# A change to a kernel

A Trainium2 kernel in raw Bass. Each change is traced through the code before it is run; then its result is given, and at the end why.

## The inputs

From the reference program:

~~~python
D_MODEL = 1024
BATCH = 1
SEQ = 1024
DEPTH = 1
DEC_BATCH = 8
DEC_SEQ = 8
PAST_LEN = 4096
PAGE_SIZE = 128
N_META = 16
MLA_HEADS = 8
MLA_Q_RANK = 256
MLA_KV_RANK = 128
MLA_NOPE = 64
MLA_ROPE = 32
MLA_V = 64
MLA_WIDTH = MLA_HEADS * MLA_V
MLA_SCALE = (MLA_NOPE + MLA_ROPE) ** -0.5
ROPE_THETA = 10000.0
Q_BLOCK = 128
HG_HEADS = 4
HG_DK = 128
HG_DV = 128
HG_WIDTH = HG_HEADS * HG_DV
HG_CHUNK = 64
N_EXPERTS = 64
TOP_K = 8
D_EXPERT = 256
D_SHARED = 256
ROUTED_SCALE = 2.5
MOE_BLOCK = 128
NORM_EPS = 1e-6
ALPHA = (2.0 * DEPTH) ** 0.25
BETA = (8.0 * DEPTH) ** -0.25
IN_SPLITS = (MLA_Q_RANK, MLA_KV_RANK, MLA_ROPE, HG_HEADS * HG_DK, HG_HEADS * HG_DK,
             HG_WIDTH, HG_WIDTH, D_MODEL, D_MODEL)
D_IN = MLA_Q_RANK + MLA_KV_RANK + MLA_ROPE + 2 * HG_HEADS * HG_DK + 2 * HG_WIDTH + 2 * D_MODEL
kernel_name = 'hybrid_mla_hgrn2_moe_step'
~~~

The reference program's inputs, by name, type and shape:

~~~text
x_prompt: float32 [1, 1024, 1024]
x_sample: float32 [8, 8, 1024]
cache_mla_ckv: float32 [1, 320, 128, 128]
cache_mla_krope: float32 [1, 320, 128, 32]
state_hgrn: float32 [1, 8, 4, 128, 128]
page_table: int32 [8, 32]
meta_tokens: float32 [16, 1024]
hg_lb_logits: float32 [2, 512]
w_in: float32 [1, 1024, 4512]
q_norm: float32 [1, 256]
kv_norm: float32 [1, 128]
w_uq: float32 [1, 256, 768]
w_uk: float32 [1, 128, 8, 64]
w_uv: float32 [1, 128, 8, 64]
hg_norm: float32 [1, 128]
w_br_mla: float32 [1, 512, 1024]
w_br_hg: float32 [1, 512, 1024]
w_out: float32 [1, 1024, 1024]
ln1_g: float32 [1, 1024]
ln1_b: float32 [1, 1024]
router_w: float32 [1, 1024, 64]
router_bias: float32 [1, 64]
w_exp_gate: float32 [1, 64, 1024, 256]
w_exp_up: float32 [1, 64, 1024, 256]
w_exp_down: float32 [1, 64, 256, 1024]
w_sh_gate: float32 [1, 1024, 256]
w_sh_up: float32 [1, 1024, 256]
w_sh_down: float32 [1, 256, 1024]
ln2_g: float32 [1, 1024]
ln2_b: float32 [1, 1024]
~~~

## The kernel

This version passes the check below. Parts that the changes do not touch are left out, as marked.

~~~python
import concourse.bass as bass
from concourse import mybir
from contextlib import ExitStack
import numpy as np
F32 = mybir.dt.float32
F32R = mybir.dt.float32r
BF16 = mybir.dt.bfloat16
I32 = mybir.dt.int32
ALU = mybir.AluOpType
ACT = mybir.ActivationFunctionType
AX = mybir.AxisListType
DM, SEQ, N_META, SAMPLES, NEW, PAST, PAGE = 1024, 1024, 16, 8, 8, 4096, 128
HEADS, NOPE, ROPE, VDIM, QRANK, CKV = 8, 64, 32, 64, 256, 128
HGH, HGD = 4, 128
EXPERTS, TOPK, DEXP = 64, 8, 256
EPS = 1e-6
ALPHA = 2.0 ** 0.25
SCALE = (NOPE + ROPE) ** -0.5
ROUTED_SCALE = 2.5
NEG = -1e30
TP = N_META + SEQ
TS = SAMPLES * NEW
T = TP + TS
NT = -(-T // 128)
LAST = T - 128 * (NT - 1)
TAIL = TP - 128 * (NT - 1)
NCH = 3
CH = T // NCH
KD = DM // 128
C_Q, C_KV, C_KR = 0, QRANK, QRANK + CKV
C_HQ = C_KR + ROPE
C_HF = C_HQ + HGH * HGD
# ... lines 33 to 47 left out
        self.tensor, self.words, self.at = tensor, words, 0
    def take(self, *shape):
        n = int(np.prod(shape))
        v = self.tensor[:, self.at:self.at + n]
        self.at += n
        assert self.at <= self.words, (self.at, self.words)
        if len(shape) == 2:
            v = v.rearrange("p (a b) -> p a b", a=shape[0])
        if len(shape) == 3:
            v = v.rearrange("p (a b c) -> p a b c", a=shape[0], b=shape[1])
        if len(shape) == 4:
            v = v.rearrange("p (a b c d) -> p a b c d", a=shape[0], b=shape[1], c=shape[2])
        return v
class Steps:
    def __init__(self, eng, sem):
        self.eng, self.sem, self.n = eng, sem, 0
    def did(self, ins):
        ins.then_inc(self.sem, 1)
        self.n += 1
        return self.n
    def settle(self):
        self.eng.wait_ge(self.sem, self.n)
    def link(self, ins):
        self.did(ins)
        self.settle()
def stage_latents(nc, S, I, O):
    arena, PS = S.arena, S.psum
    mark = arena.at
    S.ones = arena.take(128)
    wcol = arena.take(3, KD, 128)
    wkr = arena.take(2, KD, ROPE)
    sq = arena.take(3, T)
    cosT, sinT = arena.take(T), arena.take(T)
# ... lines 81 to 92 stand in the diff
    consts, w_small, ones_ready = sem("l_consts"), sem("l_wsmall"), sem("l_ones")
    w_in = [sem("l_w0"), sem("l_w1"), sem("l_w2")]
    wkr_in = sem("l_wkr")
    group_full = sem("l_full")
# ... lines 97 to 114 stand in the diff
        return PS[:, 3 * (g % 2):3 * (g % 2) + NCH, 0:CH]
    def col3(v):
        return v.rearrange("p (n c) -> p n c", n=NCH)
    block = S.block()
    @block.sync
    def _(sp):
        for g in range(3):
# ... lines 122 to 143 stand in the diff
    @block.tensor
    def _(pe):
        def product(g, out, pairs):
            if g >= 2:
                pe.wait_ge(group_free[g % 2], g // 2)
            for n in range(NCH):
                if g == 0:
                    pe.wait_ge(x_in[n], 16)
                for j, (w, x) in enumerate(pairs):
                    ins = pe.matmul(out[:, n], w, x[:, CH * n:CH * (n + 1)], start=(j == 0), stop=(j == len(pairs) - 1))
            ins.then_inc(group_full, 1)
        for g, (kind, a) in enumerate(groups):
# ... lines 156 to 159 left out
            elif kind in ("kr", "krs"):
                pe.wait_ge(wkr_in, 16)
                product(g, out[0:ROPE], [(wkr[:, int(kind == "krs"), k], S.xT[:, k]) for k in range(KD)])
            elif kind == "nq":
                evacuated(pe, 0)
                evacuated(pe, 1)
                pe.wait_ge(ones_ready, 1)
                product(g, out, [(S.ones, sq[:, j]) for j in range(2)])
            elif kind == "nkv":
                evacuated(pe, 2)
# ... lines 170 to 177 stand in the diff
                product(g, out, [(wnope[:, j, 128 * a:128 * (a + 1)], cqT[:, j]) for j in range(2)])
            elif kind == "rope":
                product(g, out, [(wrope[:, j, 128 * a:128 * (a + 1)], cqT[:, j]) for j in range(2)])
# ... lines 181 to 190 stand in the diff
                pe.wait_ge(ukT_ready, 1)
            if q >= 2:
                pe.wait_ge(row_free, q - 1)
            src = S.ckvT if w == CKV else S.krT[0:ROPE]
            for i in range(first, first + n):
                ins = pe.transpose(PS[0:p, 6 + q % 2, w * (i - first):w * (i - first + 1)],
                                   src[:, 128 * i:128 * i + p], S.ident[0:w, 0:w])
            ins.then_inc(row_full, 1)
    @block.scalar
    def _(act):
        for g, (kind, a) in enumerate(groups):
            if kind not in on_act:
                continue
            act.wait_ge(group_full, g + 1)
            if kind == "cq":
                act.copy(col3(cqT[:, a]), bank3(g))
                act.activation(col3(sq[:, a]), bank3(g), ACT.Square).then_inc(group_free[g % 2], 1)
            elif kind == "ckv":
                act.copy(col3(S.ckvT), bank3(g))
                act.activation(col3(sq[:, 2]), bank3(g), ACT.Square).then_inc(group_free[g % 2], 1)
                for g in (nq, nq + 1):
# ... lines 212 to 222 stand in the diff
        dve.wait_ge(w_small, W_SMALL)
        def norm(g, n, dst, src, gain):
            if n == CKV:
                dve.wait_ge(c_ready, 2)
            dve.tensor_scalar(col3(rstd), bank3(g), 1.0 / n, EPS, ALU.mult, ALU.add).then_inc(group_free[g % 2], 1)
            dve.wait_ge(rooted, 1 + int(n == CKV))
            own.link(dve.reciprocal(rstd, rstd))
            for d, s, w in zip(dst, src, gain):
                dve.scalar_tensor_tensor(d, s, w, rstd, ALU.mult, ALU.mult).then_inc(c_ready, 1)
        for g, (kind, a) in enumerate(groups):
            if kind in on_act:
                continue
            dve.wait_ge(group_full, g + 1)
            if kind == "kr":
                dve.tensor_tensor(col3(ra)[0:ROPE], bank3(g)[0:ROPE], col3(cosT)[0:ROPE], ALU.mult).then_inc(group_free[g % 2], 1)
            elif kind == "krs":
                dve.tensor_tensor(col3(rb)[0:ROPE], bank3(g)[0:ROPE], col3(sinT)[0:ROPE], ALU.mult).then_inc(group_free[g % 2], 1)
                evacuated(dve, g - 1)
                evacuated(dve, g)
                own.link(dve.tensor_tensor(S.krT[0:ROPE], ra[0:ROPE], rb[0:ROPE], ALU.add))
            elif kind == "nq":
                norm(g, QRANK, [cqT[:, 0], cqT[:, 1]], [cqT[:, 0], cqT[:, 1]], [gq[:, 0:1], gq[:, 1:2]])
# ... lines 245 to 258 stand in the diff
                            PS[0:p, 6 + q % 2, 0:w * n].rearrange("p (i c) -> p i c", c=w)).then_inc(row_free, 1)
    S.close(block)
    arena.at = mark
def stage_prompt_attention(nc, S, I, O):
# ... lines 263 to 452 stand in the diff
    arena, PS, sem = S.arena, S.psum, S.sem
    mark = arena.at
    GROUPS = PAST // 512
    PAIRS, HB = SAMPLES // 2, GROUPS // 2
    STEPS = 2 * PAIRS
    REST = LAST
    past_c = arena.take(2, 2 * GROUPS, 4 * CKV)
    past_r = arena.take(2, 2 * GROUPS, 4 * ROPE)
    probs = arena.take(2, 512 * HB)
    kT, krT = arena.take(2 * HB, 512), arena.take(2, 512)
    pT = arena.take(HB, 512)
# ... lines 464 to 468 left out
    NM, LS, W = arena.take(PAIRS, 3), arena.take(PAIRS, 3), arena.take(PAIRS, 3)
# ... lines 470 to 472 left out
    pages, eighth, index = (arena.take(2 * SAMPLES).bitcast(I32) for _ in range(3))
    smask, tmask = kT.rearrange("p a b -> p (a b)")[:, 0:PAIRS * REST], kT.rearrange("p a b -> p (a b)")[:, 512:512 + TAIL]
    index_ready, consts, pages_in, bf_ready, qr_ready = (sem("s_" + n) for n in ("index", "consts", "pages", "bf", "qr"))
# ... lines 476 to 478 left out
    sc_full, g_maxed, maxed, exp_done, pv_done, o_moved = (sem("s_" + n) for n in ("scf", "gm", "mx", "ex", "pv", "om"))
    turned, copied_act, copied_dve = sem("s_turn"), sem("s_cpa"), sem("s_cpd")
    pair_max, pair_w, pair_ready, m_full, m_done, own_s = (sem("s_" + n) for n in ("pm", "pw", "pr", "mf", "md", "own"))
    number, engine_of = {}, {}
    def unit(name, engine):
        number[name], engine_of[name] = len(number), engine
# ... lines 485 to 502 left out
    def bank(name):
        return 4 + number[name] % 3
    def await_copy(eng, name):
        done = sum(1 for other, n in number.items() if n <= number[name] and engine_of[other] == engine_of[name])
        eng.wait_ge(copied_act if engine_of[name] == "A" else copied_dve, done)
    def await_bank(eng, name):
        if number[name] >= 3:
            await_copy(eng, next(other for other, n in number.items() if n == number[name] - 3))
    def take_unit(eng, copy, name, dst, src):
        eng.wait_ge(turned, number[name] + 1)
        copy(dst, src).then_inc(copied_act if engine_of[name] == "A" else copied_dve, 1)
    def take_keys(eng, copy, k, j):
        if j < 2:
            take_unit(eng, copy, ("kr", k, j), krT[:, j], PS[:, bank(("kr", k, j))])
        else:
            name = ("kc", k, (j - 2) // 2, j % 2)
            take_unit(eng, copy, name, kT[:, j - 2], PS[:, bank(name)])
    def take_probs(eng, copy, k, y):
        take_unit(eng, copy, ("p", k, y), pT[:, y], PS[:, bank(("p", k, y))])
# ... lines 522 to 529 left out
    def _(pool):
# ... lines 531 to 545 left out
        for y in range(HB):
            pool.tensor_copy(qr4[ROPE * y:ROPE * (y + 1)], S.qs_r[0:ROPE]).then_inc(qr_ready, 1)
# ... lines 548 to 552 left out
    def _(pe):
        def turn_keys(k):
            n, hf, s = k // 2, k % 2, (k // 2) % 2
            pe.wait_ge(past_in[s][hf], 64 * (n // 2 + 1))
            for e in range(2):
                name = ("kr", k, e)
                await_bank(pe, name)
# ... lines 560 to 571 left out
        def scores(k):
            n = k // 2
            if k:
                pe.wait_ge(exp_done, HB * k)
            for e in range(2):
                await_copy(pe, ("kr", k, e))
            for e in range(2):
                for y in range(HB):
                    pe.matmul(PS[64 * e:64 * (e + 1), y], qr4[ROPE * y:ROPE * (y + 1), n, 64 * e:64 * (e + 1)],
                              krT[ROPE * y:ROPE * (y + 1), e], start=True, stop=False, skip_group_check=True)
            for y in range(HB):
                for e in range(2):
                    await_copy(pe, ("kc", k, y, e))
                for e in range(2):
                    ins = pe.matmul(PS[64 * e:64 * (e + 1), y], S.qs_c[:, n, 64 * e:64 * (e + 1)], kT[:, 2 * y + e],
                                    start=False, stop=True, skip_group_check=True)
                ins.then_inc(sc_full, 1)
        def turn_probs(k):
            for y in range(HB):
                name = ("p", k, y)
                pe.wait_ge(exp_done, HB * k + y + 1)
                await_bank(pe, name)
                for r in range(4):
                    ins = pe.transpose(PS[:, bank(name), 128 * r:128 * (r + 1)], probs[:, k % 2, 512 * y + 128 * r:512 * y + 128 * (r + 1)], S.ident)
                ins.then_inc(turned, 1)
        def values(k):
            n, hf, s = k // 2, k % 2, (k // 2) % 2
            if k:
                pe.wait_ge(o_moved, k)
            else:
                pe.wait_ge(tail_moved, 1)
            for y in range(HB):
                await_copy(pe, ("p", k, y))
                for r in range(4):
                    for e in range(2):
                        ins = pe.matmul(PS[64 * e:64 * (e + 1), 7, 0:CKV], pT[:, y, 128 * r + 64 * e:128 * r + 64 * (e + 1)],
                                        past_c[:, s, e * GROUPS + HB * hf + y, CKV * r:CKV * (r + 1)],
                                        start=(y == 0 and r == 0), stop=(y == HB - 1 and r == 3), skip_group_check=True)
            ins.then_inc(pv_done, 1)
# ... lines 611 to 676 left out
    def _(act):
        act.wait_ge(tail_maxed, 1)
        act.activation(probs[:, 0, 0:1024 + TAIL], PS[:, 0:3].rearrange("p b c -> p (b c)")[:, 0:1024 + TAIL], ACT.Exp, bias=tail_nm,
                       accum_out=tail_sum).then_inc(tail_exp, 1)
# ... lines 681 to 690 left out
        def exps(k, y):
            if y == 0:
                act.wait_ge(maxed, k + 1)
            act.activation(probs[:, k % 2, 512 * y:512 * (y + 1)], PS[:, y], ACT.Exp, bias=NM[:, k // 2, k % 2:k % 2 + 1],
                           accum_out=esum[:, k, y:y + 1]).then_inc(exp_done, 1)
# ... lines 696 to 724 left out
        own = Steps(dve, own_s)
# ... lines 726 to 798 left out
    arena.at = mark
def stage_recurrence_inputs(nc, S, I, O):
    arena, PS, sem = S.arena, S.psum, S.sem
# ... lines 802 to 807 left out
    group_full, group_free, lb_ready, exp_ready, own_s = sem("h_full"), [sem("h_free0"), sem("h_free1")], sem("h_lb"), sem("h_exp"), sem("h_own")
    row_full, row_free, sig_ready = sem("h_rf"), [sem("h_re0"), sem("h_re1")], sem("h_sig")
    def bank3(g):
        return PS[:, 3 * (g % 2):3 * (g % 2) + NCH, 0:CH]
    def col3(v):
        return v.rearrange("p (n c) -> p n c", n=NCH)
# ... lines 814 to 868 left out
        own = Steps(dve, own_s)
# ... lines 870 to 888 left out
    arena.at = mark
def stage_recurrence(nc, S, I, O):
    arena, PS, sem = S.arena, S.psum, S.sem
# ... lines 892 to 895 left out
    Q, K, A = arena.take(2, HGH * 128), arena.take(2, HGH * 128), arena.take(2, HGH * 128)
    TL = [arena.take(2, HGH * (128 >> l)) for l in range(LV + 1)]
# ... lines 898 to 915 left out
    kr_full, kr_copied, o_full, u_full, s_ready = sem("r_krf"), sem("r_krc"), sem("r_of"), sem("r_uf"), sem("r_sr")
    squared, ms_ready, rooted, rinv_ready, hg_ready, t_full, t_copied = (sem("r_" + x) for x in ("sq", "ms", "rt", "ri", "hg", "tf", "tc"))
# ... lines 918 to 942 left out
        def level(b, done, wait, n=128):
# ... lines 944 to 1053 left out
        own = Steps(dve, partial)
        def take_level(b, l, full, n=128, only=None):
# ... lines 1056 to 1089 left out
        def new_state(st, bank, tot, u, last=True):
# ... lines 1091 to 1141 left out
    arena.at = mark
def stage_merge(nc, S, I, O):
    arena, PS, sem = S.arena, S.psum, S.sem
# ... lines 1145 to 1151 left out
    S.wout_in = sem("m_wout")
    U = 2 * NCH
# ... lines 1154 to 1202 left out
    arena.at = mark
def stage_route(nc, S, I, O):
    arena, PS, sem = S.arena, S.psum, S.sem
# ... lines 1206 to 1208 left out
    S.w_shared = S.branches[:, 4 * DM:4 * DM + 2 * KD * DEXP].rearrange("p (j k n) -> p j k n", j=2, k=KD)
    shared_in = sem("o_sh")
    wr = arena.take(KD, EXPERTS)
    bias, eoff, one, pid = arena.take(EXPERTS), arena.take(EXPERTS), arena.take(EXPERTS), arena.take(1)
# ... lines 1213 to 1215 left out
    sums = arena.take(2, 2)
# ... lines 1217 to 1222 left out
    before, before_b = arena.take(128), arena.take(64).bitcast(BF16)
# ... lines 1224 to 1227 left out
    w_in, c_in, bf_ready = sem("o_w"), sem("o_c"), sem("o_bf")
    x_in, x1_out = [sem("o_x0"), sem("o_x1")], sem("o_out")
    mix_full, sum_ready, var_ready, rooted, x1_ready = sem("o_mix"), sem("o_sum"), sem("o_var"), sem("o_root"), sem("o_x1r")
    t_full, t_copied = sem("o_tf"), [sem("o_tc0"), sem("o_tc1")]
    logit_full, score_ready, sel_ready, place_full, entry_ready, scattered = (sem("o_" + n) for n in ("lf", "sr", "sl", "pf", "er", "sc"))
    scattered = [scattered, sem("o_sc1")]
    own_s, count_full, cols_ready, tab_full = sem("o_own"), sem("o_cf"), sem("o_cr"), sem("o_tabf")
# ... lines 1235 to 1238 left out
        for dst, name in ((gb[:, 0], "ln1_g"), (gb[:, 1], "ln1_b"), (bias, "router_bias"), (eoff, "c_eoff"), (pid, "c_pid"),
                          (token, "c_token"), (before, "c_before"), (evens[0:1], "c_evens"), (S.blocks_i[0:1, :, 0:EXPERTS], "c_main")):
# ... lines 1241 to 1273 left out
        def turn(i):
            r = rows(i)
            pe.wait_ge(x1_ready, i + 1)
            for g in range(2):
                if i:
                    pe.wait_ge(t_copied[g], i)
                for k in range(4):
                    ins = pe.transpose(PS[:, 4 + g, 128 * k:128 * k + r], S.x1[0:r, i, 512 * g + 128 * k:512 * g + 128 * (k + 1)], S.ident[0:r, 0:r])
                ins.then_inc(t_full, 1)
# ... lines 1283 to 1333 left out
    def copy_back(eng, g, i, copy):
        eng.wait_ge(t_full, 2 * i + g + 1)
        copy(S.xT[:, 4 * g:4 * g + 4, 128 * i:128 * i + rows(i)],
             PS[:, 4 + g].rearrange("p (k t) -> p k t", k=4)[:, :, 0:rows(i)]).then_inc(t_copied[g], 1)
# ... lines 1338 to 1354 left out
        own = Steps(dve, own_s)
# ... lines 1356 to 1433 left out
    arena.at = mark
def stage_shared(nc, S, I, O):
    arena, PS, sem = S.arena, S.psum, S.sem
# ... lines 1437 to 1442 left out
    wd_in, full, gate_free = sem("d_wd"), sem("d_full"), sem("d_free")
    sig_ready, h_own, h_ready, row_full, y_ready, y_out = (sem("d_" + n) for n in ("sg", "ho", "hr", "rf", "yr", "yo"))
    y_out = [y_out, sem("d_yo1"), sem("d_yo2")]
    def bank3(g):
        return PS[:, 3 * (g % 2):3 * (g % 2) + NCH, 0:CH]
    def col3(v):
        return v.rearrange("p (n c) -> p n c", n=NCH)
# ... lines 1450 to 1509 left out
    arena.at = mark
def stage_experts(nc, S, I, O):
    arena, split, PS, sem = S.arena, S.split, S.psum, S.sem
# ... lines 1513 to 1532 left out
    HI, LO = 0, 1
# ... lines 1534 to 1542 left out
    def _(sp):
# ... lines 1544 to 1551 left out
        def weights(s, j, e):
            name = ("w_exp_gate", "w_exp_up", "w_exp_down")[j]
            src = I[name][bass.ds(e, 1)].rearrange("a p n -> p (a n)")
# ... lines 1555 to 1562 left out
        with sp.Fori(0, last) as it:
            first = [first_slot(2 * it + s) for s in range(4)]
# ... lines 1565 to 1614 left out
    def _(pe):
        last = last_pair(pe)
        def turn(s, turn_, r, first=False):
            n = 2 * turn_ + s
            hf, g = r // 2, r % 2
            if r == 0:
                pe.wait_ge(xg_in[s], 32 * (turn_ + 1))
            if not (first and r < 2):
                pe.wait_ge(xr_parted[g], 2 * n + hf)
            for k in range(4):
                ins = pe.transpose(PS[:, g, HALF * k:HALF * (k + 1)], xg[0:HALF, s, hf, 512 * g + 128 * k:512 * g + 128 * (k + 1)],
                                   S.ident[0:HALF, 0:HALF])
            ins.then_inc(xr_full, 1)
# ... lines 1628 to 1784 left out
    arena.at = mark
def stage_out(nc, S, I, O):
    arena, PS, sem = S.arena, S.psum, S.sem
# ... lines 1788 to 1792 left out
    gb_in, var_ready, rooted, scaled, done, out, own_s = (sem("z_" + n) for n in ("gb", "vr", "rt", "sc", "dn", "out", "own"))
# ... lines 1794 to 1796 left out
    def _(sp):
# ... lines 1798 to 1801 left out
        for i in range(NT):
            sp.wait_ge(done, i + 1)
            if i == 0:
                sp.dma_start(O[0][0, 0:128 - N_META], y[N_META:128, 0]).then_inc(out, 16)
            elif i < NT - 1:
                sp.dma_start(O[0][0, 128 * i - N_META:128 * (i + 1) - N_META], y[:, i]).then_inc(out, 16)
            else:
                sp.dma_start(O[0][0, SEQ - TAIL:SEQ], y[0:TAIL, i]).then_inc(out, 16)
                sp.dma_start(O[1].rearrange("s n d -> (s n) d"), y[TAIL:LAST, i]).then_inc(out, 16)
        sp.wait_ge(out, 16 * (NT + 1))
    @block.scalar
    def _(act):
# ... lines 1814 to 1817 left out
        for i in range(NT):
# ... lines 1819 to 1822 left out
            act.activation(y[0:r, i], y[0:r, i], ACT.Identity, scale=mv[0:r, i, 2:3], bias=mv[0:r, i, 3:4]).then_inc(normed, 1)
    @block.gpsimd
    def _(pool):
        pool.wait_ge(gb_in, 32)
        for i in range(NT):
            r = rows(i)
            pool.wait_ge(scaled, i + 1)
            pool.tensor_tensor(y[0:r, i], y[0:r, i], gb[0:r, 1], ALU.add).then_inc(done, 1)
    @block.vector
    def _(dve):
        own = Steps(dve, own_s)
        def moments(i):
# ... lines 1835 to 1839 left out
            dve.tensor_scalar(mv[0:r, i, 1:2], mv[0:r, i, 1:2], EPS, None, ALU.add).then_inc(var_ready, 1)
# ... lines 1841 to 1858 left out
    arena.at = mark
class State:
# ... lines 1861 to 1863 left out
        self.parts = ctx.enter_context(ExitStack())
        self.big = self.parts.enter_context(nc.sbuf_tensor("big", [128, ARENA], F32))
        self.psum = ctx.enter_context(nc.psum_tensor("banks", [128, 8, 512], F32))
        self.arena = Arena(self.big, ARENA)
        self.sems = []
    def sem(self, name):
        self.sems.append(self.nc.alloc_semaphore(name))
        return self.sems[-1]
# ... lines 1872 to 1875 left out
        self.arena = Arena(self.big, ARENA - SPLIT)
# ... lines 1877 to 1888 left out
def build(nc, I, O):
    with ExitStack() as ctx:
        S = State(nc, ctx)
        a = S.arena
        S.ident = S.base.take(128)
        S.ident_b = S.base.take(64).bitcast(BF16)
        S.blocks_i = S.base.take(2, 2 * EXPERTS).bitcast(I32)
        S.pairs_i = S.base.take(1).bitcast(I32)
        S.xT = a.take(KD, T)
        branches = a.at
        S.mlaT = a.take(4, T)
        attention = a.at
        S.wuv = a.take(HEADS * VDIM)
        S.ckvT, S.krT = a.take(T), a.take(T)
        S.ckv_rows = a.take(NT, CKV)
# ... lines 1904 to 1911 stand in the diff
        stage_sample_attention(nc, S, I, O)
        S.recycle()
        a.at = attention
        S.hq = a.take(HGH, T)
        recurrence = a.at
        S.branches = S.big[:, branches:recurrence]
        S.hf = a.take(HGH, T)
        S.hrows = a.take(NT, 1024)
        S.gain_b = a.take(512)
        stage_recurrence_inputs(nc, S, I, O)
        stage_recurrence(nc, S, I, O)
        a.at = recurrence
        S.table = nc.dram_tensor("slot_table", [SLOTS, 2], I32).ap()
        S.x1_dram = nc.dram_tensor("x1_rows", [T + CAP, DM], F32).ap()
        S.y_dram = nc.dram_tensor("y_rows", [T + CAP, DM], F32).ap()
        S.x1 = a.take(NT, DM)
        kept = a.at
        S.merged = a.take(KD, T)
        S.wout = a.take(KD, DM)
# ... lines 1931 to 1933 left out
        a.at = kept
# ... lines 1935 to 1972 left out
OUTS = [(1, SEQ, DM), (SAMPLES, NEW, DM), (1, 1, TP, CKV), (1, 1, TP, ROPE), (1, 1, HGH, HGD, HGD),
        (1, SAMPLES, NEW, CKV), (1, SAMPLES, NEW, ROPE), (1, SAMPLES, HGH, HGD, HGD)]
def kernel(**inputs):
# ... lines 1976 to 1978 left out
    arrays, I = {}, {}
# ... lines 1980 to 1995 left out
    first = [C_Q, C_Q + 128, C_KV] + [c + 128 * h for h in range(HGH) for c in (C_HQ, C_HF)]
# ... lines 1997 to 2005 left out
    parts = [uq[:, :, 0:NOPE], uq[:, :, NOPE:], np.concatenate([uq[:, :, NOPE + h:], uq[:, :, NOPE:NOPE + h]], 2)]
# ... lines 2007 to 2015 left out
        I[name] = nc.dram_tensor(f"in_{name}", a.shape, mybir.dt.from_np(a.dtype), kind="ExternalInput").ap()
    O = [nc.dram_tensor(f"out_{i}", s, F32, kind="ExternalOutput").ap() for i, s in enumerate(OUTS)]
# ... lines 2018 to 2020 left out
~~~

## The check

Each version is built for the chip and then run in the instruction-level simulator with its race detector on. The run must end, and the outputs must be finite and agree with the reference within bounds. A version can fail by a data race, a semaphore race, a deadlock, NaN or inf, wrong values, a read of memory that it has not written, or a refusal by the build. The simulator fills memory that was never written with NaN and refuses most reads of bytes that still belong to an earlier tile. The race detector takes semaphore waits and drains, with what follows from them, as order. Queue order serves between TensorE's matmuls and transposes, except in the row-tile case below; on another engine it does not order a compute instruction's write after an earlier compute instruction's read, whatever the distance. It also counts as data races, when nothing orders them, two engines on one PSUM bank and 32-partition quadrant, reads included; two matmuls from different row tiles of one tiling mode into one bank and quadrant; and two Pool instructions in which different Q7 cores both read or both write the same 16 partitions, the cores being counted from each operand's start partition. A wait on an engine's compute instruction covers its earlier compute instructions. Most reads of SBUF or PSUM bytes last written under another tensor's name are refused, padding included.

## Change 1, to the kernel above

~~~diff
--- before.py
+++ after.py
@@ -81,12 +81,9 @@
     rstd = arena.take(T)
     cqT = arena.take(2, T)
     ra, rb = arena.take(T), arena.take(T)
-    qn = arena.take(2, T)
     wq = arena.take(2, HEADS * (NOPE + 2 * ROPE))
     wnope, wrope, wswap = (wq[:, :, HEADS * a:HEADS * b] for a, b in ((0, NOPE), (NOPE, NOPE + ROPE), (NOPE + ROPE, NOPE + 2 * ROPE)))
-    wuk = arena.take(HEADS * NOPE)
-    ukT = arena.take(4, 128)
-    krrow = arena.take(NT, ROPE)
+    ukT = arena.take(HEADS, 128)
     gq, gkv = arena.take(2), arena.take(1)
     sem = S.sem
     x_in = [sem(f"x_in{i}") for i in range(NCH)]
@@ -97,18 +94,18 @@
     group_free = [sem("l_free0"), sem("l_free1")]
     c_ready, rooted = sem("l_c"), sem("l_rooted")
     ukT_full, ukT_ready = sem("l_ukf"), sem("l_uk")
-    row_full, row_free, kv_out, dve_own = sem("l_rowf"), sem("l_rowe"), sem("l_out"), sem("l_dve")
+    row_full, row_free, dve_own = sem("l_rowf"), sem("l_rowe"), sem("l_dve")
     groups = [("cq", 0), ("cq", 1), ("ckv", 0), ("kr", 0), ("krs", 0), ("nq", 0), ("nkv", 0)]
     for p in range(4):
         groups += [("qn", p)]
         if p < 2:
             groups += [("rope", p), ("ropes", p)]
-        groups += [("lat", 2 * p), ("lat", 2 * p + 1)]
+    groups += [("lat", 0)]
     on_act = ("cq", "ckv", "qn", "lat")
-    W_SMALL = 16 * 6
+    W_SMALL = 16 * 7
     nq = groups.index(("nq", 0))
     row_banks = [(S.ckv_rows, CKV, 0, 4, 128), (S.ckv_rows, CKV, 4, 4, 128), (S.ckv_rows, CKV, 8, 1, LAST),
-                 (krrow, ROPE, 0, 8, 128), (krrow, ROPE, 8, 1, LAST)]
+                 (S.kr_rows, ROPE, 0, 8, 128), (S.kr_rows, ROPE, 8, 1, LAST)]
     def evacuated(eng, g):
         eng.wait_ge(group_free[g % 2], g // 2 + 1)
     def bank3(g):
@@ -122,22 +119,14 @@
             sp.dma_start(S.xT[:, :, CH * g:CH * (g + 1)], I["x_cols"][g]).then_inc(x_in[g], 16)
             sp.dma_start(wcol[:, g].rearrange("p k n -> p (k n)"), I["w_cols"][g]).then_inc(w_in[g], 16)
         sp.dma_start(S.ident, I["c_ident"]).then_inc(consts, 16)
-        sp.wait_ge(row_free, 5)
-        v = lambda o: o.rearrange("a b t c -> (a b t) c")
-        w = lambda o: o.rearrange("a s n c -> (a s n) c")
-        full = 128 * (NT - 1)
-        for dst, dsts, src in ((O[2], O[5], S.ckv_rows), (O[3], O[6], krrow)):
-            sp.dma_start(v(dst)[0:full].rearrange("(i p) c -> p i c", p=128), src[:, 0:NT - 1]).then_inc(kv_out, 16)
-            sp.dma_start(v(dst)[full:TP], src[0:TAIL, NT - 1]).then_inc(kv_out, 16)
-            sp.dma_start(w(dsts), src[TAIL:LAST, NT - 1]).then_inc(kv_out, 16)
-        sp.wait_ge(kv_out, 6 * 16)
     @block.gpsimd
     def _(pool):
         pool.dma_start(wkr.rearrange("p s k n -> p (s k n)"), I["w_kr"]).then_inc(wkr_in, 16)
         for dst, src in ((cosT, I["c_cos"]), (sinT, I["c_sin"]),
                          (gq, I["q_norm"][0].rearrange("(j p) -> p j", p=128)),
                          (gkv, I["kv_norm"].rearrange("a p -> p a")),
-                         (wuk, I["w_uk"][0].rearrange("c h n -> c (h n)")),
+                         (S.wuk, I["w_uk"][0].rearrange("c h n -> c (h n)")),
+                         (S.wuv, I["w_uv"][0].rearrange("c h v -> c (h v)")),
                          (wq.rearrange("p j n -> p (j n)"), I["w_uq"])):
             pool.dma_start(dst, src, allow_slow_non_contiguous=True).then_inc(w_small, 16)
         pool.memset(S.ones, 1.0).then_inc(ones_ready, 1)
@@ -170,8 +159,8 @@
                 product(g, out, [(S.ones, sq[:, 2])])
                 pe.wait_ge(w_small, W_SMALL)
                 pe.wait_ge(consts, 16)
-                for p in range(4):
-                    ins = pe.transpose(PS[:, 6, 128 * p:128 * (p + 1)], wuk[:, 128 * p:128 * (p + 1)], S.ident)
+                for h in range(HEADS):
+                    ins = pe.transpose(PS[0:NOPE, 6 + h // 4, 128 * (h % 4):128 * (h % 4 + 1)], S.wuk[:, NOPE * h:NOPE * (h + 1)], S.ident)
                 ins.then_inc(ukT_full, 1)
             elif kind == "qn":
                 pe.wait_ge(c_ready, 2)
@@ -181,10 +170,13 @@
             elif kind == "ropes":
                 product(g, out, [(wswap[:, j, 128 * a:128 * (a + 1)], cqT[:, j]) for j in range(2)])
             elif kind == "lat":
-                evacuated(pe, groups.index(("qn", a // 2)))
+                evacuated(pe, groups.index(("qn", 3)))
+                evacuated(pe, g - 2)
                 pe.wait_ge(ukT_ready, 1)
-                r = NOPE * (a % 2)
-                product(g, out, [(ukT[r:r + NOPE, a // 2], qn[r:r + NOPE, (a // 2) % 2])])
+                for h in range(HEADS):
+                    ins = pe.matmul(out[:, h // 4, LAST * (h % 4):LAST * (h % 4 + 1)], ukT[0:NOPE, h], S.qh[0:NOPE, h, T - LAST:T],
+                                    start=True, stop=True)
+                ins.then_inc(group_full, 1)
         pe.wait_ge(c_ready, 3)
         for q, (dst, w, first, n, p) in enumerate(row_banks):
             if q == 0:
@@ -212,11 +204,10 @@
                     evacuated(act, g)
                     act.activation(rstd, rstd, ACT.Sqrt).then_inc(rooted, 1)
             elif kind == "qn":
-                if a >= 2:
-                    act.wait_ge(group_full, groups.index(("lat", 2 * (a - 2) + 1)) + 1)
-                act.copy(col3(qn[:, a % 2]), bank3(g)).then_inc(group_free[g % 2], 1)
+                act.mul(col3(S.qh[0:NOPE, 2 * a]), bank3(g)[0:NOPE], SCALE)
+                act.mul(col3(S.qh[0:NOPE, 2 * a + 1]), bank3(g)[NOPE:2 * NOPE], SCALE).then_inc(group_free[g % 2], 1)
             elif kind == "lat":
-                act.mul(col3(S.qlat[:, a]), bank3(g), SCALE).then_inc(group_free[g % 2], 1)
+                act.copy(S.qlat.rearrange("p (b h) t -> p b (h t)", b=2), bank3(g)[:, 0:2, 0:4 * LAST]).then_inc(group_free[g % 2], 1)
     @block.vector
     def _(dve):
         own = Steps(dve, dve_own)
@@ -245,14 +236,17 @@
             elif kind == "nkv":
                 norm(g, CKV, [S.ckvT], [S.ckvT], [gkv[:, 0:1]])
                 dve.wait_ge(ukT_full, 1)
-                dve.tensor_copy(ukT.rearrange("p a b -> p (a b)"), PS[:, 6]).then_inc(ukT_ready, 1)
+                dve.tensor_copy(ukT[0:NOPE].rearrange("p a b -> p (a b)"), PS[0:NOPE, 6:8].rearrange("p a b -> p (a b)")).then_inc(ukT_ready, 1)
             elif kind == "rope":
                 dve.scalar_tensor_tensor(col3(ra), bank3(g), SCALE, col3(cosT), ALU.mult, ALU.mult).then_inc(group_free[g % 2], 1)
             elif kind == "ropes":
                 dve.scalar_tensor_tensor(col3(rb), bank3(g), SCALE, col3(sinT), ALU.mult, ALU.mult).then_inc(group_free[g % 2], 1)
                 evacuated(dve, g - 1)
                 evacuated(dve, g)
-                own.link(dve.tensor_tensor(S.qrope[:, a], ra, rb, ALU.add))
+                for j in range(4):
+                    r = slice(ROPE * j, ROPE * (j + 1))
+                    own.did(dve.tensor_tensor(S.qh[NOPE:NOPE + ROPE, 4 * a + j], ra[r], rb[r], ALU.add))
+                own.settle()
         for q, (dst, w, first, n, p) in enumerate(row_banks):
             dve.wait_ge(row_full, q + 1)
             dve.tensor_copy(dst[0:p, first:first + n],
@@ -263,190 +257,224 @@
     arena, PS, sem = S.arena, S.psum, S.sem
     mark = arena.at
     QT = NT - 1
-    krz = arena.take(4, T)
-    ql, qr = arena.take(2, 128 * QT), arena.take(2, 128 * QT)
-    probs = arena.take(2, 128 * QT)
-    probsT = arena.take(QT, 128)
-    oT = arena.take(128)
-    mla_rows = arena.take(QT, HEADS * VDIM)
-    sums, nmax, rinv = arena.take(4), arena.take(4), arena.take(4)
+    kh = arena.take(HEADS, 128 * QT)
+    vr = arena.take(QT, HEADS * VDIM)
+    probs = arena.take(4, 128 * QT)
+    pT = arena.take(4, 128 * QT)
     causal = arena.take(128)
     causal_b = arena.take(64).bitcast(BF16)
-    setup, wuv_in, krz_zero, krz_ready, bf_ready = sem("a_setup"), sem("a_wuv"), sem("a_krz0"), sem("a_krz"), sem("a_bf")
-    q_staged, s_full, max_ready, p_ready = sem("a_q"), sem("a_s"), sem("a_max"), sem("a_p")
-    lo_full, lo_copied, hi_full, hi_copied = sem("a_lof"), sem("a_loc"), sem("a_hif"), sem("a_hic")
-    o_full, o_copied, r_full, r_ready, rinv_ready = sem("a_of"), sem("a_oc"), sem("a_rf"), sem("a_rr"), sem("a_ri")
-    t_full, t_copied = sem("a_tf"), [sem("a_tc0"), sem("a_tc1")]
-    UNITS = [(s, i) for s in range(2) for i in range(QT)]
-    W = len(UNITS)
-    HI = QT - 4
-    def hi_count(it, w):
-        return 2 * HI * it + sum(1 for x in range(w + 1) if UNITS[x][1] >= 4)
+    UNITS = [(p, i, e) for p in range(HEADS // 2) for i in (7, 0, 6, 1, 5, 2, 4, 3) for e in range(2)]
+    U = len(UNITS)
+    sums, nmax = arena.take(U), arena.take(U)
+    setup, bf_ready, kr_ready, kv_out = sem("a_setup"), sem("a_bf"), sem("a_kr"), sem("a_out")
+    s_full, max_ready, exp_done, p_ready = sem("a_s"), sem("a_max"), sem("a_e"), sem("a_p")
+    staged, copied_act, copied_dve = sem("a_st"), sem("a_cpa"), sem("a_cpd")
+    o_full, o_copied, own_s, picked = sem("a_of"), sem("a_oc"), sem("a_own"), sem("a_pick")
+    K = NOPE + ROPE
+    at, last_in, waits_for, turn = [], [None] * 4, [], 0
+    for w, (p, i, e) in enumerate(UNITS):
+        n = 1 if i < 4 else 2
+        at.append(turn % 4)
+        waits_for.append(max((x for x in last_in[turn % 4:turn % 4 + n] if x is not None), default=None))
+        for b in range(n):
+            last_in[turn % 4 + b] = w
+        turn += n
+    number, engine_of = {}, {}
+    def unit(name, engine):
+        number[name], engine_of[name] = len(number), engine
+    def parts(w):
+        return range(2 if UNITS[w][1] >= 4 else 1)
+    unit(("k", 0, 0), "A")
+    unit(("k", 0, 1), "D")
+    for i in range(QT):
+        unit(("v", i), "DA"[i % 2])
+    for step in range(2, U + 2):
+        w = step - 2
+        for c in parts(w):
+            unit(("p", w, c), "A" if c == 0 else "DA"[w % 2])
+        if w % 16 == 8 and w + 8 < U:
+            unit(("k", w // 16 + 1, 0), "A")
+            unit(("k", w // 16 + 1, 1), "D")
+    def bank(name):
+        return (4, 5, 7)[number[name] % 3]
+    def await_copy(eng, name):
+        done = sum(1 for other, n in number.items() if n <= number[name] and engine_of[other] == engine_of[name])
+        eng.wait_ge(copied_act if engine_of[name] == "A" else copied_dve, done)
+    def await_bank(eng, name):
+        if number[name] >= 3:
+            await_copy(eng, next(other for other, n in number.items() if n == number[name] - 3))
+    def span(w):
+        return 128 * (UNITS[w][1] + 1)
+    def scores_of(w):
+        return PS[:, at[w]:at[w] + len(parts(w))].rearrange("p b c -> p (b c)")[:, 0:span(w)]
     block = S.block()
     @block.sync
     def _(sp):
         sp.dma_start(causal, I["c_causal"]).then_inc(setup, 16)
-        sp.dma_start(S.wuv, I["w_uv"][0].rearrange("c h v -> c (h v)")).then_inc(wuv_in, 16)
+        v = lambda o: o.rearrange("a b t c -> (a b t) c")
+        w = lambda o: o.rearrange("a s n c -> (a s n) c")
+        full = 128 * (NT - 1)
+        for dst, dsts, src in ((O[2], O[5], S.ckv_rows), (O[3], O[6], S.kr_rows)):
+            sp.dma_start(v(dst)[0:full].rearrange("(i p) c -> p i c", p=128), src[:, 0:NT - 1]).then_inc(kv_out, 16)
+            sp.dma_start(v(dst)[full:TP], src[0:TAIL, NT - 1]).then_inc(kv_out, 16)
+            sp.dma_start(w(dsts), src[TAIL:LAST, NT - 1]).then_inc(kv_out, 16)
+        sp.wait_ge(kv_out, 6 * 16)
     @block.gpsimd
     def _(pool):
-        def stage_q(h, a, s):
-            pool.tensor_copy(ql[:, s], h(S.qlat)).then_inc(q_staged, 1)
-            pool.tensor_copy(qr[:, s], a(S.qrope)).then_inc(q_staged, 1)
-        for s in range(2):
-            stage_q(lambda v: v[:, s, 0:128 * QT], lambda v: v[:, 0, 0:128 * QT], s)
-        with pool.Fori(0, HEADS // 2 - 1) as it:
-            for s in range(2):
-                pool.wait_ge(s_full, W * it + QT * (s + 1))
-                stage_q(lambda v: v[:, bass.ds(2 * it + 2 + s, 1), 0:128 * QT].rearrange("p a t -> p (a t)"),
-                        lambda v: v[:, bass.ds((it + 1) // 2, 1), 0:128 * QT].rearrange("p a t -> p (a t)"), s)
+        for h in range(2, HEADS):
+            pool.wait_ge(kr_ready, h)
+            pool.tensor_copy(kh[NOPE:K, h], S.krT[0:ROPE, 0:128 * QT]).then_inc(kr_ready, 1)
+        pool.wait_ge(kr_ready, HEADS)
+        own = Steps(pool, picked)
+        for p in range(4):
+            for e in range(2):
+                c = TAIL + NEW * (2 * p + e)
+                own.link(pool.tensor_copy(S.qs_c[:, p, 64 * e:64 * (e + 1)].rearrange("p (h t) -> p h t", h=HEADS), S.qlat[:, :, c:c + NEW]))
+        own.link(pool.tensor_copy(S.qt_c.rearrange("p (h t) -> p h t", h=HEADS), S.qlat[:, :, 0:TAIL]))
+        for h in range(HEADS):
+            src = S.qh[NOPE:K, h, T - LAST:T]
+            own.link(pool.tensor_copy(S.qt_r[0:ROPE, TAIL * h:TAIL * (h + 1)], src[:, 0:TAIL]))
+            for p in range(4):
+                dst = S.qs_r[0:ROPE, p].rearrange("p (e h t) -> p e h t", e=2, h=HEADS)[:, :, h]
+                own.link(pool.tensor_copy(dst, src[:, TAIL + 2 * NEW * p:TAIL + 2 * NEW * (p + 1)].rearrange("p (e t) -> p e t", e=2)))
     @block.tensor
     def _(pe):
-        pe.wait_ge(krz_ready, 4)
-        pe.wait_ge(bf_ready, 2)
-        pe.wait_ge(wuv_in, 16)
-        with pe.Fori(0, HEADS // 2) as it:
-            def scores(w):
-                s, i = UNITS[w]
-                if i == 0:
-                    pe.wait_ge(q_staged, 4 * it + 2 * (s + 1))
-                if w >= 2:
-                    pe.wait_ge(p_ready, W * it + w - 1)
-                keys = 128 * (i + 1)
-                for c in range(-(-keys // 512)):
-                    n = min(512, keys - 512 * c)
-                    out = PS[:, 2 * (w % 2) + c, 0:n]
-                    diag = i // 4 == c
-                    pe.matmul(out, ql[:, s, 128 * i:128 * (i + 1)], S.ckvT[:, 512 * c:512 * c + n], start=True, stop=False)
-                    ins = pe.matmul(out, qr[:, s, 128 * i:128 * (i + 1)],
-                                    krz[:, bass.ds((it % 2) * 2 + s, 1), 512 * c:512 * c + n],
-                                    start=False, stop=not diag)
-                    if diag:
-                        d = 128 * (i % 4)
-                        ins = pe.matmul(PS[:, 2 * (w % 2) + c, d:d + 128], S.ident_b, causal_b, start=False, stop=True)
-                ins.then_inc(s_full, 1)
-            def turn(w):
-                i = UNITS[w][1]
-                pe.wait_ge(p_ready, W * it + w + 1)
-                for j in range(i + 1):
-                    if j == 4:
-                        if hi_count(0, w) > 1:
-                            pe.wait_ge(hi_copied, hi_count(it, w) - 1)
-                    if j == 0 and w:
-                        pe.wait_ge(lo_copied, W * it + w)
-                    ins = pe.transpose(PS[:, 4 + j // 4, 128 * (j % 4):128 * (j % 4 + 1)],
-                                       probs[:, w % 2, 128 * j:128 * (j + 1)], S.ident)
-                    if j == min(3, i):
-                        ins.then_inc(lo_full, 1)
-                    elif j == i:
-                        ins.then_inc(hi_full, 1)
-            def values(w):
-                i = UNITS[w][1]
-                pe.wait_ge(lo_copied, W * it + w + 1)
-                if i >= 4:
-                    pe.wait_ge(hi_copied, hi_count(it, w))
-                if w:
-                    pe.wait_ge(o_copied, W * it + w)
-                for j in range(i + 1):
-                    ins = pe.matmul(PS[:, 6, 0:128], S.ckv_rows[:, j], probsT[:, j], start=(j == 0), stop=(j == i))
-                ins.then_inc(o_full, 1)
-            def out_rows(w):
-                s, i = UNITS[w]
-                pe.wait_ge(o_copied, W * it + w + 1)
-                if w:
-                    pe.wait_ge(r_ready, W * it + w)
-                pe.matmul(PS[:, 7, 0:VDIM], oT, S.wuv[:, bass.ds((2 * it + s) * VDIM, VDIM)],
-                          start=True, stop=True).then_inc(r_full, 1)
-            for step in range(W + 3):
-                if step < W:
-                    scores(step)
-                if step >= 3:
-                    out_rows(step - 3)
-                if 2 <= step < W + 2:
-                    values(step - 2)
-                if 1 <= step < W + 1:
-                    turn(step - 1)
-        pe.wait_ge(r_ready, W * (HEADS // 2))
-        for i in range(QT):
-            for k in range(4):
-                ins = pe.transpose(PS[:, i, 128 * k:128 * (k + 1)], mla_rows[:, i, 128 * k:128 * (k + 1)], S.ident)
-            ins.then_inc(t_full, 1)
-    def copy_back(eng, g, copy):
-        for i in range(g, QT, 2):
-            eng.wait_ge(t_full, i + 1)
-            copy(S.mlaT[:, :, 128 * i:128 * (i + 1)], PS[:, i].rearrange("p (k t) -> p k t", k=4)).then_inc(t_copied[g], 1)
+        def keys(p, c):
+            name = ("k", p, c)
+            await_bank(pe, name)
+            pe.matmul(PS[:, bank(name)], S.wuk[:, 128 * p:128 * (p + 1)], S.ckvT[:, 512 * c:512 * (c + 1)],
+                      start=True, stop=True).then_inc(staged, 1)
+        def value_rows(i):
+            name = ("v", i)
+            await_bank(pe, name)
+            pe.matmul(PS[:, bank(name)], S.ckvT[:, 128 * i:128 * (i + 1)], S.wuv, start=True, stop=True).then_inc(staged, 1)
+        def scores(w):
+            p, i, e = UNITS[w]
+            h = 2 * p + e
+            if w % 16 == 0:
+                await_copy(pe, ("k", p, 0))
+                await_copy(pe, ("k", p, 1))
+            if w % 16 < 2:
+                pe.wait_ge(kr_ready, h + 1)
+            if w == 0:
+                pe.wait_ge(bf_ready, 2)
+            if waits_for[w] is not None:
+                pe.wait_ge(exp_done, waits_for[w] + 1)
+            for c in parts(w):
+                n = min(512, span(w) - 512 * c)
+                diag = i // 4 == c
+                ins = pe.matmul(PS[:, at[w] + c, 0:n], S.qh[0:K, h, 128 * i:128 * (i + 1)], kh[0:K, h, 512 * c:512 * c + n],
+                                start=True, stop=not diag)
+                if diag:
+                    d = 128 * (i % 4)
+                    ins = pe.matmul(PS[:, at[w] + c, d:d + 128], S.ident_b, causal_b, start=False, stop=True)
+            ins.then_inc(s_full, 1)
+        def turn_probs(w):
+            pe.wait_ge(p_ready, w + 1)
+            for c in parts(w):
+                name = ("p", w, c)
+                await_bank(pe, name)
+                for j in range(4 * c, min(4 * c + 4, UNITS[w][1] + 1)):
+                    ins = pe.transpose(PS[:, bank(name), 128 * (j % 4):128 * (j % 4 + 1)], probs[:, w % 4, 128 * j:128 * (j + 1)], S.ident)
+                ins.then_inc(staged, 1)
+        def values(m):
+            p, i, _ = UNITS[2 * m]
+            if m == 0:
+                for t in range(QT):
+                    await_copy(pe, ("v", t))
+            if m:
+                pe.wait_ge(o_copied, m)
+            for e in range(2):
+                for c in parts(2 * m + e):
+                    await_copy(pe, ("p", 2 * m + e, c))
+            for j in range(i + 1):
+                for e in range(2):
+                    h = 2 * p + e
+                    ins = pe.matmul(PS[VDIM * e:VDIM * (e + 1), 6, 0:128], vr[:, j, VDIM * h:VDIM * (h + 1)],
+                                    pT[:, (2 * m + e) % 4, 128 * j:128 * (j + 1)], start=(j == 0), stop=(j == i), skip_group_check=True)
+            ins.then_inc(o_full, 1)
+        for c in range(2):
+            keys(0, c)
+        for step in range(U + 4):
+            if step < U:
+                scores(step)
+            if step == 1:
+                for i in range(QT):
+                    value_rows(i)
+            if step >= 4 and step % 2 == 0:
+                values(step // 2 - 2)
+            if 2 <= step < U + 2:
+                w = step - 2
+                turn_probs(w)
+                if w % 16 == 8 and w + 8 < U:
+                    for c in range(2):
+                        keys(w // 16 + 1, c)
+    def take_keys(eng, copy, p, c):
+        name = ("k", p, c)
+        eng.wait_ge(staged, number[name] + 1)
+        copy(kh[0:NOPE, 2 * p, 512 * c:512 * (c + 1)], PS[0:NOPE, bank(name)])
+        copy(kh[0:NOPE, 2 * p + 1, 512 * c:512 * (c + 1)], PS[NOPE:2 * NOPE, bank(name)]).then_inc(copied_act if c == 0 else copied_dve, 1)
+    def take_values(eng, copy, i, done):
+        name = ("v", i)
+        eng.wait_ge(staged, number[name] + 1)
+        copy(vr[:, i], PS[:, bank(name)]).then_inc(done, 1)
+    def take_probs(eng, copy, w, c, done):
+        name = ("p", w, c)
+        eng.wait_ge(staged, number[name] + 1)
+        n = min(512, span(w) - 512 * c)
+        copy(pT[:, w % 4, 512 * c:512 * c + n], PS[:, bank(name), 0:n]).then_inc(done, 1)
     @block.scalar
     def _(act):
-        act.wait_ge(krz_zero, 1)
-        for j in range(4):
-            act.copy(krz[ROPE * j:ROPE * (j + 1), j], S.krT[0:ROPE]).then_inc(krz_ready, 1)
-        with act.Fori(0, HEADS // 2) as it:
-            for step in range(W + 2):
-                if step < W:
-                    w = step
-                    i = UNITS[w][1]
-                    act.wait_ge(max_ready, W * it + w + 1)
-                    if w >= 2:
-                        act.wait_ge(lo_full, W * it + w - 1)
-                        if UNITS[w - 2][1] >= 4:
-                            act.wait_ge(hi_full, hi_count(it, w - 2))
-                    if w >= 4:
-                        act.wait_ge(rinv_ready, W * it + w - 3)
-                    keys = 128 * (i + 1)
-                    src = PS[:, 2 * (w % 2):2 * (w % 2) + 2].rearrange("p b c -> p (b c)")[:, 0:keys]
-                    act.activation(probs[:, w % 2, 0:keys], src, ACT.Exp, bias=nmax[:, w % 4:w % 4 + 1],
-                                   accum_out=sums[:, w % 4:w % 4 + 1]).then_inc(p_ready, 1)
-                if step >= 2:
-                    w = step - 2
-                    act.wait_ge(o_full, W * it + w + 1)
-                    act.copy(oT, PS[:, 6, 0:128]).then_inc(o_copied, 1)
-                if 1 <= step < W + 1:
-                    w = step - 1
-                    n = min(4, UNITS[w][1] + 1)
-                    act.wait_ge(lo_full, W * it + w + 1)
-                    act.copy(probsT[:, 0:n].rearrange("p a b -> p (a b)"), PS[:, 4, 0:128 * n]).then_inc(lo_copied, 1)
-        copy_back(act, 0, act.copy)
+        act.copy(kh[NOPE:K, 0], S.krT[0:ROPE, 0:128 * QT]).then_inc(kr_ready, 1)
+        act.copy(kh[NOPE:K, 1], S.krT[0:ROPE, 0:128 * QT]).then_inc(kr_ready, 1)
+        take_keys(act, act.copy, 0, 0)
+        for step in range(U + 4):
+            if step < U:
+                act.wait_ge(max_ready, step + 1)
+                act.activation(probs[:, step % 4, 0:span(step)], scores_of(step), ACT.Exp, bias=nmax[:, step:step + 1],
+                               accum_out=sums[:, step:step + 1]).then_inc(exp_done, 1)
+            if step == 1:
+                for i in range(1, QT, 2):
+                    take_values(act, act.copy, i, copied_act)
+            if step >= 4 and step % 2 == 0:
+                m = step // 2 - 2
+                p, i, _ = UNITS[2 * m]
+                act.wait_ge(o_full, m + 1)
+                act.copy(S.mlaT[:, p, 128 * i:128 * (i + 1)], PS[:, 6, 0:128]).then_inc(o_copied, 1)
+            if 2 <= step < U + 2:
+                w = step - 2
+                for c in parts(w):
+                    if engine_of[("p", w, c)] == "A":
+                        take_probs(act, act.copy, w, c, copied_act)
+                if w % 16 == 8 and w + 8 < U:
+                    take_keys(act, act.copy, w // 16 + 1, 0)
     @block.vector
     def _(dve):
-        dve.memset(krz.rearrange("p a b -> p (a b)"), 0.0).then_inc(krz_zero, 1)
+        own = Steps(dve, own_s)
+        def normalise(w):
+            dve.wait_ge(exp_done, w + 1)
+            own.link(dve.reciprocal(sums[:, w:w + 1], sums[:, w:w + 1]))
+            dve.tensor_scalar(probs[:, w % 4, 0:span(w)], probs[:, w % 4, 0:span(w)], sums[:, w:w + 1], None, ALU.mult).then_inc(p_ready, 1)
+        dve.tensor_copy(S.ident_b, S.ident).then_inc(bf_ready, 1)
+        take_keys(dve, dve.tensor_copy, 0, 1)
         dve.wait_ge(setup, 16)
         dve.tensor_copy(causal_b, causal).then_inc(bf_ready, 1)
-        dve.tensor_copy(S.ident_b, S.ident).then_inc(bf_ready, 1)
-        with dve.Fori(0, HEADS // 2) as it:
-            for step in range(W + 3):
-                if step < W:
-                    w = step
-                    keys = 128 * (UNITS[w][1] + 1)
-                    dve.wait_ge(s_full, W * it + w + 1)
-                    src = PS[:, 2 * (w % 2):2 * (w % 2) + 2].rearrange("p b c -> p (b c)")[:, 0:keys]
-                    dve.tensor_reduce(nmax[:, w % 4:w % 4 + 1], src, AX.X, ALU.max, negate=True).then_inc(max_ready, 1)
-                if step >= 3:
-                    w = step - 3
-                    s, i = UNITS[w]
-                    dve.wait_ge(p_ready, W * it + w + 1)
-                    dve.reciprocal(rinv[:, w % 4:w % 4 + 1], sums[:, w % 4:w % 4 + 1]).then_inc(rinv_ready, 1)
-                    dve.wait_ge(rinv_ready, W * it + w + 1)
-                    dve.wait_ge(r_full, W * it + w + 1)
-                    dve.tensor_scalar(mla_rows[:, i, bass.ds((2 * it + s) * VDIM, VDIM)], PS[:, 7, 0:VDIM],
-                                      rinv[:, w % 4:w % 4 + 1], None, ALU.mult).then_inc(r_ready, 1)
-                if 1 <= step < W + 1 and UNITS[step - 1][1] >= 4:
-                    w = step - 1
-                    n = UNITS[w][1] + 1 - 4
-                    dve.wait_ge(hi_full, hi_count(it, w))
-                    dve.tensor_copy(probsT[:, 4:4 + n].rearrange("p a b -> p (a b)"), PS[:, 5, 0:128 * n]).then_inc(hi_copied, 1)
-        copy_back(dve, 1, dve.tensor_copy)
-        first = 128 * QT
-        for p in range(4):
-            for e in range(2):
-                c = first + TAIL + NEW * (2 * p + e)
-                dve.tensor_copy(S.qs_c[:, p, 64 * e:64 * (e + 1)].rearrange("p (h t) -> p h t", h=HEADS), S.qlat[:, :, c:c + NEW])
-        dve.tensor_copy(S.qt_c.rearrange("p (h t) -> p h t", h=HEADS), S.qlat[:, :, first:first + TAIL])
-        for h in range(HEADS):
-            j = ROPE * (h % 4)
-            src = S.qrope[j:j + ROPE, h // 4]
-            dve.tensor_copy(S.qt_r[0:ROPE, TAIL * h:TAIL * (h + 1)], src[:, first:first + TAIL])
-            for p in range(4):
-                dst = S.qs_r[0:ROPE, p].rearrange("p (e h t) -> p e h t", e=2, h=HEADS)[:, :, h]
-                dve.tensor_copy(dst, src[:, first + TAIL + 2 * NEW * p:first + TAIL + 2 * NEW * (p + 1)].rearrange("p (e t) -> p e t", e=2))
+        for step in range(U + 2):
+            if step < U:
+                dve.wait_ge(s_full, step + 1)
+                dve.tensor_reduce(nmax[:, step:step + 1], scores_of(step), AX.X, ALU.max, negate=True).then_inc(max_ready, 1)
+            if step == 1:
+                for i in range(0, QT, 2):
+                    take_values(dve, dve.tensor_copy, i, copied_dve)
+            if 1 <= step < U + 1:
+                normalise(step - 1)
+            if 2 <= step < U + 2:
+                w = step - 2
+                for c in parts(w):
+                    if engine_of[("p", w, c)] == "D":
+                        take_probs(dve, dve.tensor_copy, w, c, copied_dve)
+                if w % 16 == 8 and w + 8 < U:
+                    take_keys(dve, dve.tensor_copy, w // 16 + 1, 1)
     S.close(block)
     arena.at = mark
 def stage_sample_attention(nc, S, I, O):
@@ -1904,8 +1932,10 @@
         S.qs_c, S.qs_r = a.take(4, 128), a.take(4, 128)
         S.qt_c, S.qt_r = a.take(128), a.take(128)
         queries = a.at
-        S.qlat = a.take(HEADS, T)
-        S.qrope = a.take(2, T)
+        S.qh = a.take(HEADS, T)
+        S.qlat = a.take(HEADS, LAST)
+        S.wuk = a.take(HEADS * NOPE)
+        S.kr_rows = a.take(NT, ROPE)
         stage_latents(nc, S, I, O)
         stage_prompt_attention(nc, S, I, O)
         a.at = queries
~~~

### Trace

1. Hunks in order.
- Latents buffers: `qn`, `wuk` and `krrow` go; `ukT` becomes `take(HEADS, 128)`.
- Semaphores and groups: `kv_out` moves out, one `lat` group replaces eight, `W_SMALL` becomes 112, and row banks target `S.kr_rows`.
- Sync: the six output DMAs leave latents. Pool loads `S.wuk` and also `S.wuv`.
- PE: eight per-head transposes into banks 6 and 7; `lat` becomes eight K=64 matmuls.
- ACT: `qn` goes to `S.qh[0:64]`; `lat` becomes one copy.
- DVE: `ukT` copy from two banks; rope sums go to `S.qh[64:96]`.
- Prompt attention is rewritten: `kh`, `vr`, four-slot `probs` and `pT`, score banks 0-3, staging banks 4, 5, 7, output bank 6.
- Build: `S.qh`, a small `S.qlat`, `S.wuk`, `S.kr_rows`.

2. Space. T=1104, NT=9, LAST=80, TAIL=16. Words before `queries`: 8832+4416+512+2208+1152+1024+256 = 18400. The new query part is 8832+640+512+288 = 10272, giving 28672. Attention adds 8192+4096+4096+4096+192+128 = 20800, total 49472. The old latents stage reached 29440+20323 = 49763 in the same arena, so 49472 fits. New latents reaches 46499.

3. Groups are now cq0, cq1, ckv, kr, krs, nq, nkv (0-6), qn0=7, rope0=8, ropes0=9, qn1=10, rope1=11, ropes1=12, qn2=13, qn3=14, lat=15. Can `lat` read `S.qh` early or overwrite banks 3-5? `evacuated(pe, 14)` waits for free0 >= 8, the eighth even group; ACT's increment on the second `mul` covers its earlier instructions, hence all nope writes. `evacuated(pe, 13)` waits for free1 >= 7. Each earlier product waits for its predecessor of the same parity, so no other increment can supply those counts. `group_full` reaches 16, and ACT waits for 16.

4. `lat` arithmetic: the output is `out[:, h//4, 80*(h%4):...]`, at most 320 of 368 columns. The eight one-matmul groups use disjoint columns; a later `start` clears bits, not data, and nothing accumulates afterwards. `SCALE` was applied in `act.mul`, so the plain copy is right. The copy views two banks of 320 words, matching `(b h) t` with four heads of 80.

5. Do banks 6 and 7 collide with the row transposes? DVE copies `PS[0:NOPE, 6:8]` and then raises `ukT_ready`. PE waits for it at q=0 before bank 6, and bank 7 comes at q=1 behind that wait. `S.wuk` arrives among seven Pool loads: cos, sin, gq, gkv, wuk, wuv, wq = 112, exactly `W_SMALL`.

6. Rope sums: `ra[r]` and `rb[r]` start in the same quadrant 32j, avoiding the two-input hang the Trainium skill describes under VectorE. Output at partition 64 for head `4a+j` matches the 32-column head blocks. `own.settle()` after four `did` calls precedes the next write of `ra`, so the write-after-read is closed. ACT reads partitions 64:128 and writes 0:64, each starting at a quadrant boundary.

7. The moved output DMAs. `kr_rows` and `ckv_rows` come from DVE copies in the previous block, separated by `S.close(block)`, whose body is left out. They read rows 0:80 of the ninth slot, all of them written. The wait for 96 matches six DMAs.

8. Score banks. For i = 7,7,0,0,6,6,1,1,5,5,2,2,4,4,3,3, `turn%4` gives 0,2,0,1,2,0,2,3,0,2,0,1,2,0,2,3, and 24 turns per head pair return to bank 0. No pair straddles bank 3. Unit 5 uses banks 0-1, last held by units 2 and 3, so it waits for exp 3. `exp_done` follows `max_ready`, so DVE's read of the bank is covered too.

9. `kh` readiness. ACT raises `kr_ready` to 1 and 2; Pool waits for h before each of its copies, so value h+1 has only one source. PE waits for h+1 at `w % 16 < 2`. The wait for the previous count also separates the Pool copies, and `own.link` separates all 49 selection copies, so the Q7 core warning has no open pair. Nope rows come from `await_copy` of both key units. Every row of `kh[0:96]` and `qh[0:96]` in use is written.

10. Staging numbers: k00=0, k01=1, v0..v7=2..9, p(0,0)=10, p(0,1)=11, p(1,0)=12, p(1,1)=13. PE issues exactly this order. ACT takes k00, v1, v3, v5, v7, then its probability parts; DVE takes k01, v0, v2, v4, v6, then part 1 of even units. Each order agrees with `await_copy` counting. p(0,0) uses bank 5 and waits for number 7, v5. p(1,1) waits for p(0,0), which ACT takes at step 2. No bank is read by a second engine meanwhile.

11. Could the waits form a cycle? At step 4 PE issues scores(4) after exp 1, then values(0), needing ACT's step-3 copies and DVE's step-2 copy. Those require only scores up to 3. ACT step 4 needs scores(4), then values(0), both issued before turn_probs(2). At step 10, key (1,1) waits for p(8,0). ACT reaches that after exp 10 and output 3, whose PE work precedes it. Score unit 16 needs those keys at step 16. The last step, 67, is odd; values(31) is at 66, inside U+4. No cycle appears.

12. Slot reuse of `probs[w%4]`: exp(s) overwrites unit s-4. At step s-1 ACT waited for `staged` of p(s-3,0), numbered after every part of s-4. PE transposes complete in order, so both reads are finished, including a part DVE copies. DVE's earlier write is ordered through `p_ready`.

13. Slot reuse of `pT[w%4]`: DVE never waits for `o_full`. Is its part-1 write for even w ordered after the old values read? That read is values((w-4)/2) at PE step w, while turn_probs(w) is at step w+2. DVE waits for the later `staged`; the Trainium skill's tensor-engine page has matmuls completing in program order. Closed. ACT has both this order and `o_full`.

14. Output. `vr[:, j, 64h:...]` with `pT` gives v by query rows on partitions 64e. The two heads interleave in bank 6 on different quadrants, and the PSUM page limits `start` clearing to the quadrants written. `o_copied >= m` protects the next pair. Partition 64e+v of chunk p is the layout of the old row transposes. Normalising before the transpose preserves the result; the reciprocal is linked before its use, and columns of `sums` and `nmax` are never reused.

15. Selected queries: `c = 16+8(2p+e)` tops out at 80, the width of `qlat`. Rope slices start at T-80=1024, the old `first`. Tokens match.

16. Weighing: no fault was found. The riskiest new access is DVE's overwrite of a `pT` slot without its own wait for values, closed by `eng.wait_ge(staged, number[name] + 1)` behind PE order. Residual risk lies in lines left out. The forecast is a pass.

Verdict before the run: it passes the check (chance of passing: 88 in 100).

### Result

The version passed the check. It also gave the right result on a Trainium2 chip.

## Why change 1 passed

A near version failed with a data race:

~~~text
RaceCondition: Serialization hazard (Pool instruction with Q7 core 0 writing SBUF partitions 64-79 then Pool instruction with Q7 core 4 writing SBUF partitions 64-79): the earlier instruction is Pool instruction #19 and engine Pool is only synchronized with Pool instructions through #13 when the current instruction issues; two Q7 cores both reading, or both writing, the same 16 SBUF partitions at the same time can corrupt data and hang the Pool engine (seen on trn2 hardware). Make the Pool engine wait for the earlier instruction's completion before it issues the current one.
Earlier instruction:
[cut]
~~~

From that version to this one:

~~~diff
--- before.py
+++ after.py
@@ -270,5 +270,5 @@
     s_full, max_ready, exp_done, p_ready = sem("a_s"), sem("a_max"), sem("a_e"), sem("a_p")
     staged, copied_act, copied_dve = sem("a_st"), sem("a_cpa"), sem("a_cpd")
-    o_full, o_copied, own_s = sem("a_of"), sem("a_oc"), sem("a_own")
+    o_full, o_copied, own_s, picked = sem("a_of"), sem("a_oc"), sem("a_own"), sem("a_pick")
     K = NOPE + ROPE
     at, last_in, waits_for, turn = [], [None] * 4, [], 0
@@ -323,16 +323,19 @@
     def _(pool):
         for h in range(2, HEADS):
+            pool.wait_ge(kr_ready, h)
             pool.tensor_copy(kh[NOPE:K, h], S.krT[0:ROPE, 0:128 * QT]).then_inc(kr_ready, 1)
+        pool.wait_ge(kr_ready, HEADS)
+        own = Steps(pool, picked)
         for p in range(4):
             for e in range(2):
                 c = TAIL + NEW * (2 * p + e)
-                pool.tensor_copy(S.qs_c[:, p, 64 * e:64 * (e + 1)].rearrange("p (h t) -> p h t", h=HEADS), S.qlat[:, :, c:c + NEW])
-        pool.tensor_copy(S.qt_c.rearrange("p (h t) -> p h t", h=HEADS), S.qlat[:, :, 0:TAIL])
+                own.link(pool.tensor_copy(S.qs_c[:, p, 64 * e:64 * (e + 1)].rearrange("p (h t) -> p h t", h=HEADS), S.qlat[:, :, c:c + NEW]))
+        own.link(pool.tensor_copy(S.qt_c.rearrange("p (h t) -> p h t", h=HEADS), S.qlat[:, :, 0:TAIL]))
         for h in range(HEADS):
             src = S.qh[NOPE:K, h, T - LAST:T]
-            pool.tensor_copy(S.qt_r[0:ROPE, TAIL * h:TAIL * (h + 1)], src[:, 0:TAIL])
+            own.link(pool.tensor_copy(S.qt_r[0:ROPE, TAIL * h:TAIL * (h + 1)], src[:, 0:TAIL]))
             for p in range(4):
                 dst = S.qs_r[0:ROPE, p].rearrange("p (e h t) -> p e h t", e=2, h=HEADS)[:, :, h]
-                pool.tensor_copy(dst, src[:, TAIL + 2 * NEW * p:TAIL + 2 * NEW * (p + 1)].rearrange("p (e t) -> p e t", e=2))
+                own.link(pool.tensor_copy(dst, src[:, TAIL + 2 * NEW * p:TAIL + 2 * NEW * (p + 1)].rearrange("p (e t) -> p e t", e=2)))
     @block.tensor
     def _(pe):
~~~

The easiest place to break was Pool's own order. `kh[NOPE:K, h]` starts at partition 64, so core 0 writes 64-79; `S.qs_c` starts at 0, so core 4 writes 64-79. The rule is the message's: two Q7 cores both writing, or both reading, the same 16 partitions need a wait on the earlier Pool instruction. The Trainium skill's GPSIMD page adds that consecutive Pool instructions are no barrier between cores.

The near version had no Pool wait between these copies and was refused with core 0, then core 4, writing 64-79. The printed part of the message names no tensors; the pair that fits is a `kh` copy followed by a `qs_c` copy, the first core 0 then core 4 write order among the printed copies.

Here `pool.wait_ge(kr_ready, h)` makes each `kh` copy wait for the earlier ones, and `pool.wait_ge(kr_ready, HEADS)` waits for the last before the first `qs_c` write. `own.link` then settles each of the 49 selection copies. It also closes a read pair: `S.qt_c` reads `S.qlat` with core 4 on 64-79, and the next copy reads `S.qh[NOPE:K, ...]` with core 0 there. A version lacking only one of these waits was not run.

The trace in hindsight. The forecast was right. Step 9 decided the Pool risk, but only partly: it credited the per-copy waits and `own.link`, yet never named `pool.wait_ge(kr_ready, HEADS)`, which separates the last `kh` copy from the first `qs_c` copy, nor the change of start partition. Step 16 ranked a `pT` slot as the riskiest access instead. Step 15 is false in "tops out at 80": the largest `c` is 16+8*7 = 72, and the slice ends at 80. The recounted space sums, bank sequence, group counts and 49 copies hold. Step 7 rested on the left-out body of `S.close(block)`; the pass settles that doubt for this kernel.

To carry over. When work moves onto Pool, count the Q7 cores from each operand's start partition, and where the start changes between copies (here 64 and 0) so that different cores both read or both write the same 16 partitions, find a wait or an explicit drain for the earlier copy's completion, including at the seam between two loops.
